# A change to a kernel

A Trainium2 kernel in raw Bass. Each change is traced through the code before it is run; then its result is given, and at the end why.

## The inputs

From the reference program:

~~~python
D_MODEL = 1024
BATCH = 1
SEQ = 512
DEPTH = 1
CHUNK = 64
BAND_PREV = 8
BAND = (BAND_PREV + 1) * CHUNK
REL_CLIP = 256
N_REL = REL_CLIP + CHUNK
W_A = D_MODEL // 2
HEAD_A = 64
H_A = W_A // HEAD_A
W_B = D_MODEL // 2
HEAD_B = 64
H_B = W_B // HEAD_B
DECAY_LORA = 64
A_LORA = 64
GATE_LORA = 128
D_FF = 4 * D_MODEL
ATT_COLS = 3 * W_A
RWKV_COLS = 3 * W_B + DECAY_LORA + A_LORA + GATE_LORA
GATE_COLS = 2 * D_MODEL
IN_COLS = ATT_COLS + RWKV_COLS + GATE_COLS
RMS_EPS = 1e-6
GN_EPS = HEAD_B * 1e-5
NEG_INF = -1e30
DEPTH_2 = 2
N_EVEN = (DEPTH_2 + 1) // 2
N_ODD = DEPTH_2 // 2
MIX_WIDTH = D_MODEL
HALF = MIX_WIDTH // 2
ML_HEADS = 4
ML_HD = HALF // ML_HEADS
ML_CHUNK = 64
FOX_HEADS = 8
FOX_HD = HALF // FOX_HEADS
FOX_QBLOCK = 128
SSM_HEADDIM = 64
SSM_HEADS = HALF // SSM_HEADDIM
SSM_GROUPS = 2
SSM_HPG = SSM_HEADS // SSM_GROUPS
SSM_STATE = 128
SSM_CONV = 4
SSM_CHUNK = 128
SSM_CONV_CH = HALF + 2 * SSM_GROUPS * SSM_STATE
POOL_WINDOWS = (2, 4, 8, 16)
FFN_CONV = 3
def setup_inputs(seed=0):
    out = dict(first_inputs(seed))
    for name, value in second_inputs(seed + 1).items():
        if name != "x":
            out[name + "_2"] = value
    return out
def setup_inputs(seed=0):
    import zlib
    import numpy as np
    out = dict(_drawn_inputs(seed))
    spreads = {}
    factors = {'ev_ml_norm_2': 8.0,
     'od_conv_b_2': 8.0,
     'od_d_skip_2': 8.0,
     'od_ssm_norm_2': 8.0,
     'od_pool_b_2': 8.0,
     'od_pool_scale_2': 2.824,
     'ffn_conv_b_2': 6.562}
    for name, (base, spread) in spreads.items():
        noise = np.random.default_rng([zlib.crc32(name.encode()), seed]).standard_normal(out[name].shape)
        drawn = base * np.exp(spread * noise) if base else spread * noise
        out[name] = __import__('jax').numpy.asarray(drawn.astype(out[name].dtype))
    for name, factor in factors.items():
        out[name] = (out[name] * factor).astype(out[name].dtype)
    return out
~~~

## The kernel

This version passes the check below. Parts that the changes do not touch are left out, as marked.

~~~python
from contextlib import ExitStack
import numpy as np
import concourse.bass as bass
from concourse import mybir
F32 = mybir.dt.float32
F32R = mybir.dt.float32r
BF16 = mybir.dt.bfloat16
I32 = mybir.dt.int32
ALU = mybir.AluOpType
ACT = mybir.ActivationFunctionType
AX_X = mybir.AxisListType.X
# ... lines 12 to 17 stand in the diff
KH = HALF // P
HEADS = 8
HD = 64
ML_HEADS = 4
# ... lines 22 to 25 left out
FF2 = 2816 // P
NEG = -1e30
RMS_EPS = 1e-6
LN_EPS = 1e-5
GN_EPS = HD * 1e-5
# ... lines 31 to 42 left out
               ("tile", 6), ("tile", 7), ("tile", 12), ("tile", 13), ("tile", 14), ("tile", 15)
               ) + tuple(("out", m) for m in range(8))
# ... lines 45 to 50 stand in the diff
WORK = 50
VECTORS = [("pre_mix_g", 8), ("gate_bias", 16), ("shift_mu", 14), ("w0", 4), ("a0", 4), ("k_k", 4),
# ... lines 53 to 67 left out
    at, out = 0, {}
# ... lines 69 to 72 left out
class Signal:
    def __init__(self, sem):
        self.sem, self.base = sem, 0
    def at(self, n):
        return self.base + n
    def close(self, n):
        self.base += n
class Chain:
    def __init__(self, sem):
        self.sem, self.n = sem, 0
    def mark(self, ins):
        self.n += 1
        ins.then_inc(self.sem, 1)
        return self.n
    def link(self, eng, ins):
        eng.wait_ge(self.sem, self.mark(ins))
class Weights:
    def __init__(self, raw, split, landed, high_done, low_done, unit_used, source, n_units):
        self.raw, self.split, self.landed, self.source, self.n_units = raw, split, landed, source, n_units
        self.high_done, self.low_done, self.unit_used = high_done, low_done, unit_used
        self.block, self.loaded, self.highs, self.lows, self.used = 0, 0, 0, 0, 0
        self.release = []
    def take(self, pe):
        unit, i = divmod(self.block, UNIT)
# ... lines 97 to 100 left out
    def free(self, ins, signal=None, n=0):
        if self.block % UNIT == 0:
            if signal is None:
                self.used += 1
                ins.then_inc(self.unit_used, 1)
                self.release.append((self.unit_used, self.used))
            else:
                self.release.append((signal.sem, signal.at(n)))
    def ahead(self):
        return min(self.n_units, len(self.release) + SPLIT - 1)
    def load(self, sp, upto=None):
# ... lines 112 to 117 left out
    def round_high(self, act, scalar, upto=None):
        while self.highs < (self.ahead() if upto is None else min(self.ahead(), upto)):
            u = self.highs
            act.wait_ge(self.landed[u % RING], 16 * (u // RING + 1))
            if u >= SPLIT:
                act.wait_ge(*self.release[u - SPLIT])
            scalar.activation(self.split[:, u % SPLIT, 0, :], self.raw[:, u % RING, :],
                              ACT.Copy).then_inc(self.high_done, 1)
            self.highs += 1
    def subtract_low(self, pool, gpsimd, upto=None):
        while self.lows < (self.ahead() if upto is None else min(self.ahead(), upto)):
            u = self.lows
            pool.wait_ge(self.high_done, u + 1)
            gpsimd.tensor_tensor(self.split[:, u % SPLIT, 1, :], self.raw[:, u % RING, :],
                                 self.split[:, u % SPLIT, 0, :].bitcast(F32), ALU.subtract
# ... lines 133 to 138 stand in the diff
        self.high, self.ready = high, ready
    def count(self, signal):
        return sum(n for sig, n in self.counts if sig is signal)
    def close(self):
        for signal, n in self.counts:
            signal.close(n)
def network(nc, x_t, vectors, constants, rel_rev, stream, bias_line, bias_rows, gate_rows, out_t):
    n_units = stream.shape[0]
    ctx = ExitStack()
    with ctx:
        def sb(name, shape, dt=F32):
            return ctx.enter_context(nc.sbuf_tensor(name, shape, dt))
        def sem(name):
            return ctx.enter_context(nc.semaphore(name))
# ... lines 153 to 155 left out
        xs = sb("x_split", [P, 2, KD, T], F32R)
# ... lines 157 to 165 left out
        hidden2 = split_over("hidden2_split", 0, FF2)
# ... lines 167 to 170 left out
        first_high = half_over("first_high", 43, 1)
        mean_weights = nc.alloc_sbuf_tensor_at("mean_weights", [P, P], F32R, offset=arena_at + 44 * T * 4)
# ... lines 173 to 177 left out
        col = sb("col", [P, 128])
# ... lines 179 to 183 left out
        def v(name, i=0, n=1, rows=P):
            a = vec_cols[name][0] + i
            return vec[0:rows, a:a + n]
# ... lines 187 to 189 left out
        ident = c("ident")
        eps_of = {RMS_EPS: c("eps", 0, 1), LN_EPS: c("eps", 1, 1), GN_EPS: c("eps", 2, 1)}
        one = ones[:, 0:1]
        dve_chain = Chain(sem("dve_chain"))
# ... lines 194 to 200 left out
        wts = Weights(raw_units, split_units, [sem(f"unit_landed_{i}") for i in range(RING)], sem("unit_high"),
                      sem("unit_low"), sem("unit_used"), stream, n_units)
        tile_ready = Signal(sem("tile_ready"))
        tile_read = Signal(sem("tile_read"))
# ... lines 205 to 213 left out
        pe_out = Signal(sem("pe_out"))
        pe_out2 = Signal(sem("pe_out2"))
        pe_out3 = Signal(sem("pe_out3"))
        score_out = Signal(sem("score_out"))
        ready_out = Signal(sem("ready_out"))
        zero_out = Signal(sem("zero_out"))
        dma_out = Signal(sem("dma_out"))
        norm_pe = Signal(sem("norm_pe"))
        norm_act = Signal(sem("norm_act"))
        norm_dve = Signal(sem("norm_dve"))
        norm_pool = Signal(sem("norm_pool"))
# ... lines 225 to 230 stand in the diff
            return ps[rows, b, a:a + n]
        def tok(k, c0, n=P):
            return slice(c0 * P, c0 * P + n)
        def half(hh):
            return slice(HD * (hh % 2), HD * (hh % 2) + HD)
        def split_product(pe, out, n_k, rhs, signal, n, ready=None, shift=None):
            for k in range(n_k):
                if ready is not None:
                    ready(pe, k)
                high, low = wts.take(pe)
                last = k == n_k - 1
# ... lines 242 to 248 left out
        def first_products(pe, rhs, before):
            unit = wts.block // UNIT
# ... lines 251 to 259 left out
            def low_part(m, i):
                k = before.order[i]
                high, _ = weights(m, k)
# ... lines 263 to 270 left out
            for m in range(AT_FIRST):
                for i in range(UNIT - APART, UNIT):
# ... lines 273 to 275 left out
                    if m == 0:
                        before.ready(pe, before.order[i])
                    ins = low_part(m, i)
# ... lines 279 to 291 stand in the diff
                    pe.wait_ge(prior.sem, prior.at(m - 3))
                split_product(pe, bank(m % 4), n_k, rhs, tile_ready, m + 1, late if m == AT_FIRST else None)
                if beside is not None:
                    beside(pe, m)
        def weight_programs(block, act=True, before=None):
            u0 = wts.lows
            @block.sync
            def _(sp):
# ... lines 300 to 307 stand in the diff
                @block.scalar
                def _(a):
                    wts.round_high(a, S)
        def of(t):
            return lambda half, k: t[:, half, k, :]
        def nothing(engine):
            pass
        def xt(t):
            return x[:, t, :]
        def wt(a):
            return lambda t: w[:, a + t, :]
        SQ_SUM, X_SUM, SQ, NEG_MEAN = 46, 47, 48, 45
        LAST_SQ = SQ + (KD - 1) % 2
        FACTOR, MEAN, SUMS, SPREAD_MEAN = 7, 6, 5, 4
        def column_sums(pe, b, a, tiles):
            for i in range(NT):
                for j, tile in enumerate(tiles):
                    ins = TE.matmul(bank(b, a + i, 1), tile[:, tok(0, i)], one, start=(j == 0),
                                    stop=(j == len(tiles) - 1))
            ins.then_inc(norm_pe.sem, 1)
        def spread_columns(pe, b, at):
            for i in range(NT):
                ins = TE.matmul(bank(b, i * P, P), col[:, at + i:at + i + 1].to_broadcast([P, P]), ident,
                                start=True, stop=True)
            ins.then_inc(norm_pe.sem, 1)
# ... lines 333 to 340 left out
        def factor_dve(dve, n_act):
            dve.wait_ge(norm_act.sem, norm_act.at(n_act))
            V.reciprocal(col[:, 8:12], col[:, 8:12]).then_inc(norm_dve.sem, 1)
        def root_after_linear(act, eps, n_dve):
            act.wait_ge(norm_dve.sem, norm_dve.at(n_dve))
            S.activation(col[:, 8:12], col[:, 4:8], ACT.Sqrt, bias=eps_of[eps]).then_inc(norm_act.sem, 1)
# ... lines 347 to 361 left out
        def in_pairs(dve, first, second):
            marks = []
            for t in range(KD + 1):
                if t < KD:
                    marks.append(dve_chain.mark(first(t)))
                if t >= 1:
                    dve.wait_ge(dve_chain.sem, marks[t - 1])
                    second(t - 1)
        def subtract_low(eng, src, t, sig):
            eng.tensor_tensor(xs[:, 1, t, :], src, xs[:, 0, t, :].bitcast(F32), ALU.subtract).then_inc(sig.sem, 1)
# ... lines 372 to 374 left out
            def scaled(t):
                return V.scalar_tensor_tensor(w[:, y0 + t, :], w[:, y0 + t, :], v(gain, t), bank(FACTOR), ALU.mult,
                                              ALU.mult)
# ... lines 378 to 380 left out
        def post_mix_pre_ffn():
            scaled, added = add_normed(0, "post_mix_g")
            def act(a):
                root_after_linear(a, RMS_EPS, 1)
                for t in range(KD):
                    a.wait_ge(norm_dve.sem, norm_dve.at(t + 3))
                    S.activation(xs[:, 0, t, :], xt(t), ACT.Identity, scale=v("pre_ffn_g", t)).then_inc(norm_high.sem, 1)
                    S.activation(w[:, FFN_SQUARES + t, :], xt(t), ACT.Square).then_inc(norm_act.sem, 1)
# ... lines 389 to 403 left out
            return Before(pe=squares_after_linear, act=act, dve=dve, pool=nothing, high=high_scaled,
                          ready=lambda p, t: p.wait_ge(norm_low.sem, norm_low.at(t + 1)),
                          counts=((norm_pe, 3), (norm_act, KD + 1), (norm_dve, KD + 2), (norm_high, KD),
                                  (norm_low, KD)))
        def post_ffn():
            scaled, added = add_normed(36, "post_ffn_g")
            def act(a):
                root_after_linear(a, RMS_EPS, 1)
                for t in range(KD):
                    a.wait_ge(norm_dve.sem, norm_dve.at(t + 3))
                    S.activation(xs[:, 0, t, :], xt(t), ACT.Copy).then_inc(norm_high.sem, 1)
            def dve(d):
                mean_square_dve(d)
                d.wait_ge(norm_pe.sem, norm_pe.at(3))
                in_pairs(d, scaled, added)
            def pool(p):
                for t in range(KD):
                    p.wait_ge(norm_high.sem, norm_high.at(t + 1))
                    subtract_low(G, xt(t), t, norm_low2)
            return Before(pe=squares_after_linear, act=act, dve=dve, pool=pool, high=high_scaled,
                          ready=lambda p, t: p.wait_ge(norm_low2.sem, norm_low2.at(t + 1)),
                          counts=((norm_pe, 3), (norm_act, 1), (norm_dve, KD + 2), (norm_high, KD), (norm_low2, KD)))
        def layer_norm(name, layer, split=True):
            def pe(p):
                p.wait_ge(norm_dve.sem, norm_dve.at(-1))
                column_sums(p, SUMS, 4, (w[:, SQ_SUM, :],))
                p.wait_ge(norm_dve.sem, norm_dve.at(0))
                column_sums(p, MEAN, 4, (w[:, X_SUM, :],))
                p.wait_ge(norm_act.sem, norm_act.at(0))
                column_sums(p, FACTOR, 4, (w[:, LAST_SQ, :],))
                p.wait_ge(norm_dve.sem, norm_dve.at(1))
                spread_columns(p, SPREAD_MEAN, 0)
                p.wait_ge(norm_dve.sem, norm_dve.at(3))
                spread_columns(p, FACTOR, 8)
            def act(a):
                root_after_linear(a, LN_EPS, 2)
                for t in range(KD):
                    b = v(name + "_b", KD * layer + t)
                    a.wait_ge(norm_dve.sem, norm_dve.at(t + 4))
                    if split:
                        S.activation(xs[:, 0, t, :], xt(t), ACT.Identity, bias=b).then_inc(norm_high.sem, 1)
                    S.activation(xt(t), xt(t), ACT.Identity, bias=b).then_inc(norm_act.sem, 1)
            def dve(d):
                mean, var = col[:, 0:4], col[:, 4:8]
                d.wait_ge(norm_pe.sem, norm_pe.at(2))
                V.tensor_scalar(mean, bank(MEAN, 4, 4), -1.0 / D, None, ALU.mult).then_inc(norm_dve.sem, 1)
                d.wait_ge(norm_dve.sem, norm_dve.at(1))
                dve_chain.link(d, V.scalar_tensor_tensor(var, bank(MEAN, 4, 4), -1.0 / D, mean, ALU.mult, ALU.mult))
                dve_chain.link(d, V.scalar_tensor_tensor(var, bank(SUMS, 4, 4), 1.0 / D, var, ALU.mult, ALU.subtract))
                d.wait_ge(norm_pe.sem, norm_pe.at(3))
                dve_chain.link(d, V.scalar_tensor_tensor(var, bank(FACTOR, 4, 4), 1.0 / D, var, ALU.mult, ALU.add))
                V.tensor_scalar(var, var, 0.0, None, ALU.max).then_inc(norm_dve.sem, 1)
                factor_dve(d, 1)
                def centred(t):
                    if t == 0:
                        d.wait_ge(norm_pe.sem, norm_pe.at(4))
                    return V.tensor_tensor(xt(t), xt(t), bank(SPREAD_MEAN), ALU.add)
                def scaled(t):
                    if t == 0:
                        d.wait_ge(norm_pe.sem, norm_pe.at(5))
                    V.scalar_tensor_tensor(xt(t), xt(t), v(name + "_g", KD * layer + t), bank(FACTOR), ALU.mult,
                                           ALU.mult).then_inc(norm_dve.sem, 1)
                in_pairs(d, centred, scaled)
            def pool(p):
                for t in range(KD):
                    p.wait_ge(norm_act.sem, norm_act.at(t + 2))
                    p.wait_ge(norm_high.sem, norm_high.at(t + 1))
                    subtract_low(G, xt(t), t, norm_low2)
            counts = ((norm_pe, 5), (norm_act, 1 + KD), (norm_dve, 3 + KD))
# ... lines 473 to 478 stand in the diff
            def pe(p):
                p.wait_ge(norm_act.sem, norm_act.at(4))
                factor_pe(p, [w[:, SQS + t, :] for t in range(4)])
            def act(a):
                def high(t):
                    S.activation(dst[:, 0, t, :], w[:, YS + t, :], ACT.Copy).then_inc(norm_high.sem, 1)
                for t in range(4):
                    a.wait_ge(dve_out2.sem, dve_out2.at(t + 1))
                    S.activation(w[:, SQS + t, :], w[:, YS + t, :], ACT.Square).then_inc(norm_act.sem, 1)
# ... lines 488 to 495 left out
            def dve(d):
                def low(t, n):
# ... lines 498 to 505 left out
                    V.scalar_tensor_tensor(w[:, YS + t, :], w[:, YS + t, :], v("ssm_norm", t), bank(FACTOR), ALU.mult,
                                           ALU.mult).then_inc(norm_dve.sem, 1)
# ... lines 508 to 515 left out
            def ready(p, t):
                p.wait_ge(norm_low.sem, norm_low.at(place(t)))
# ... lines 518 to 521 left out
        def to_token_major(jobs, read, scaled=None):
# ... lines 523 to 590 left out
        def stage_qkv():
            N, SPARE, FACTOR_AT = 12, (48, 3), 49
            SQS = (28, 29, 30, 31, 3, 4, 5, 6)
# ... lines 594 to 652 left out
                def high(t):
                    act.wait_ge(x_landed[t // 2], 16)
                    S.activation(raw_split[:, 0, t, :], xt(t), ACT.Identity,
                                 scale=v("pre_mix_g", t)).then_inc(norm_high.sem, 1)
                def square(t):
                    S.activation(w[:, SQS[t], :], xt(t), ACT.Square).then_inc(norm_act.sem, 1)
# ... lines 659 to 1461 left out
        def stage_merge():
            GA, MG = 24, 28
            SQS = 38
# ... lines 1465 to 1572 left out
            def _(dve):
# ... lines 1574 to 1600 left out
                for m in range(KD):
# ... lines 1602 to 1612 left out
                    V.tensor_tensor(merged_split[:, 1, m, :], mg, merged_split[:, 0, m, :].bitcast(F32),
                                    ALU.subtract).then_inc(low_out.sem, 1)
# ... lines 1615 to 1623 left out
            high_out.close(KD)
# ... lines 1625 to 1631 stand in the diff
            shift = 1 if centre else 0
# ... lines 1633 to 1638 stand in the diff
                    p.wait_ge(tile_read.sem, tile_read.at(1))
                    TE.matmul(bank(FACTOR), w[:, NEG_MEAN, 0:P], xt(0), start=True,
                              stop=True).then_inc(norm_pe.sem, 1)
                if before is not None:
                    before.pe(pe)
                    first_products(pe, src, before)
# ... lines 1645 to 1651 stand in the diff
                                      stop=True).then_inc(norm_pe.sem, 1)
# ... lines 1653 to 1656 left out
                    else:
# ... lines 1658 to 1663 stand in the diff
                if before is not None:
# ... lines 1665 to 1671 stand in the diff
                        S.activation(first_high[:, 0, :], xt(0), ACT.Copy).then_inc(side_act.sem, 1)
                    for t in () if sums is None or m == 0 else (0, 1) if m == 1 else (m,):
# ... lines 1674 to 1677 left out
                        if t >= 2:
                            act.wait_ge(norm_dve.sem, squares_added(t - 2))
                        S.activation(w[:, SQ + t % 2, :], out(t), ACT.Square).then_inc(norm_act.sem, 1)
            @block.vector
            def _(dve):
                def add_square(k):
# ... lines 1684 to 1686 left out
                    dve.wait_ge(norm_dve.sem, squares_added(k))
                if centre:
                    dve_chain.link(dve, V.memset(w[:, NEG_MEAN, 0:P], -1.0 / P))
                if scaled:
                    V.tensor_copy(mean_weights[:, :], w[:, NEG_MEAN, 0:P]).then_inc(dve_out2.sem, 1)
                if before is not None:
                    before.dve(dve)
                for m in range(KD):
                    if centre and m >= 1 and not scaled:
                        dve_chain.link(dve, V.scalar_tensor_tensor(xt(m), xt(m), ALPHA, bank(FACTOR), ALU.mult,
# ... lines 1697 to 1702 stand in the diff
                    elif mode == "copy":
                        ins = V.tensor_copy(out(m), bank(m % 4))
                    else:
                        ins = V.tensor_tensor(out(m), out(m), bank(m % 4), ALU.add)
                    ins.then_inc(tile_read.sem, 1)
                    if centre and m == 0:
                        dve.wait_ge(norm_pe.sem, norm_pe.at(pe0 + 1))
                        V.tensor_tensor(xt(0), xt(0), bank(FACTOR), ALU.add).then_inc(norm_dve.sem, 1)
                    if centre and m >= 1:
# ... lines 1712 to 1717 left out
                        else:
# ... lines 1719 to 1729 stand in the diff
                side_act.close(1)
                dve_out2.close(1)
            if before is not None:
                before.close()
        FFN_SQUARES, FFN_FACTOR = 8, 44
        def stage_relu2_up(before=None, prior=None):
            n_tiles = FF1 // 2
            RL, SQ = 32, 34
            u0 = wts.block // UNIT
            factor = w[:, FFN_FACTOR, :]
# ... lines 1740 to 1809 left out
        ROWS = 28
        ML_PARTS, FORGET_PARTS = ROWS + 4, ROWS + 5
# ... lines 1812 to 1933 left out
        def stage_even_mix():
# ... lines 1935 to 1937 left out
            VF, VM, SQUARES, SPREAD_TILE = 40, 36, 30, 34
# ... lines 1939 to 2263 left out
                def root(i):
                    act.wait_ge(var_out.sem, var_out.at(i + 1))
                    S.activation(col[:, 12:12 + ML_HEADS], col[:, 8:8 + ML_HEADS], ACT.Sqrt, scale=1.0 / P,
                                 bias=eps_of[LN_EPS]).then_inc(side_act.sem, 1)
# ... lines 2268 to 2339 left out
            norm_high.close(2 * NT)
            norm_low.close(NT)
            norm_low2.close(NT)
# ... lines 2343 to 2349 stand in the diff
            weight_programs(block, act=False, before=before)
            def taps(m):
                ch = layer * 132 + (m % 2) * FF2 + m // 2
                return [v("ffn_w", ch + 44 * i) for i in range(3)]
            @block.scalar
            def _(act):
                def gate(j):
                    act.wait_ge(tile_read.sem, tile_read.at(2 * j + 2))
                    S.activation(w[:, y0 + 4 + j % 2, :], w[:, y0 + (2 * j + 1) % 4, :], ACT.Sigmoid
# ... lines 2359 to 2365 stand in the diff
                    act.wait_ge(tile_ready.sem, tile_ready.at(m + 1))
                    if m >= 4:
                        act.wait_ge(low_out.sem, low_out.at((m - 4) // 2 + 1))
                    S.activation(w[:, y0 + m % 4, :], bank(m % 4), ACT.Identity, scale=taps(m)[2],
                                 bias=v("ffn_b", layer * 44 + (m % 2) * FF2 + m // 2)).then_inc(act_out.sem, 1)
# ... lines 2371 to 2406 left out
        XTK, YS, PO = 16, 20, 24
# ... lines 2408 to 2414 stand in the diff
                if m == 1:
                    for k in range(KD):
                        ins = TE.matmul(ps[0:8, 4, :], v("od_dt", 8 * k, 8), xt(k), start=(k == 0), stop=(k == KD - 1))
# ... lines 2418 to 2459 left out
            def pool_mean(dve, g):
                win, u = WINDOWS[g], w[:, PL + g, :]
                a, b = w[:, PO + g, :], w[:, 28 + g, :]
                src, s = u, 1
                while s < win:
# ... lines 2465 to 2467 left out
                    src, s = dst, 2 * s
                V.tensor_scalar(src[:, 16:T], src[:, 16:T], 1.0 / win, None, ALU.mult)
                dve_chain.link(dve, V.tensor_tensor(src[:, 0:16], src[:, 0:16], c("inv_count", 16 * g, 16), ALU.mult))
                V.tensor_tensor(a, src, u, ALU.subtract).then_inc(dve_out.sem, 1)
# ... lines 2472 to 2477 left out
            def _(pe):
                product(pe, 16, KD, of(xs), tile_read, before, dt_pe)
# ... lines 2480 to 2486 stand in the diff
                    dt_act(act, n)
                    if m >= 12:
                        continue
                    i = gated.index(m)
                    if m >= 4:
                        act.wait_ge(tile_ready.sem, tile_ready.at(n + 1))
                        S.activation(w[:, m, :], bank(n % 4), ACT.Identity, scale=v("conv_w", 24 + m - 4),
                                     bias=v("conv_b", m - 4)).then_inc(act_out.sem, 1)
# ... lines 2495 to 2533 left out
        def stage_ssd():
# ... lines 2535 to 2592 left out
            tile_ready.close(n_items)
            pe_out.close(n_items)
# ... lines 2595 to 2604 stand in the diff
            @block.vector
            def _(dve):
# ... lines 2607 to 2618 stand in the diff
            ("band", stage_band),
            ("rwkv_in", stage_rwkv_in),
# ... lines 2621 to 2624 left out
            ("down_a", lambda: stage_linear(FF1 // 2, of(hidden1), "copy", wt(36))),
            ("up_b", lambda: stage_relu2_up(prior=tile_read)),
            ("down_b", lambda: stage_linear(FF1 // 2, of(hidden1), "add", wt(36), sums="squares")),
            ("even_in", stage_even_in),
            ("even_mix", stage_even_mix),
# ... lines 2630 to 2643 stand in the diff
            for _, run in steps:
                run()
        assert wts.block == n_units * UNIT, (wts.block, n_units * UNIT)
# ... lines 2647 to 2677 left out
        at, k = cols[name]
# ... lines 2679 to 2695 left out
    put("ssm_norm", tiled(a["od_ssm_norm_2"]))
# ... lines 2697 to 2717 left out
        at, k = cols[name]
# ... lines 2719 to 2735 left out
def kernel(**inputs):
# ... lines 2737 to 2750 left out
    rows = nc.dram_tensor("bias_rows", (HEADS, P * (DIAG_PAD + 1)), F32, kind="Internal").ap()
    gates = nc.dram_tensor("gate_rows", (len(EARLY_GATES), P, T), F32, kind="Internal").ap()
    out = nc.dram_tensor("out_t", (D, T), F32, kind="ExternalOutput").ap()
# ... lines 2754 to 2756 left out
~~~

## The check

Each version is built for the chip and then run in the instruction-level simulator with its race detector on. The run must end, and the outputs must be finite and agree with the reference within bounds. A version can fail by a data race, a semaphore race, a deadlock, NaN or inf, wrong values, a read of memory that it has not written, or a refusal by the build. The simulator fills memory that was never written with NaN and refuses most reads of bytes that still belong to an earlier tile.

## Change 1, to the kernel above

~~~diff
--- before.py
+++ after.py
@@ -12,6 +12,7 @@
 P = 128
 T = 512
 NT = T // P
+TH = T // 2
 D = 1024
 KD = D // P
 HALF = D // 2
@@ -45,6 +46,7 @@
 EVEN_ORDER = [m for kind, m in EVEN_FIRST + EVEN_BESIDE if kind == "tile"]
 LEVELS = 7
 AT_FIRST, APART = 3, 2
+BY_HALVES = 2
 UNIT = 8
 RING = 3
 SPLIT = 3
@@ -133,6 +135,7 @@
                                  ).then_inc(self.low_done, 1)
             self.lows += 1
 class Before:
+    halves = False
     def __init__(self, pe, act, dve, pool, high, ready, counts, order=tuple(range(KD))):
         self.order = order
         self.pe, self.act, self.dve, self.pool, self.counts = pe, act, dve, pool, counts
@@ -225,6 +228,7 @@
         norm_high = Signal(sem("norm_high"))
         norm_low = Signal(sem("norm_low"))
         norm_low2 = Signal(sem("norm_low2"))
+        seam_pe, seam_act, seam_dve = Signal(sem("seam_pe")), Signal(sem("seam_act")), Signal(sem("seam_dve"))
         side_pe, side_act, side_dve = Signal(sem("side_pe")), Signal(sem("side_act")), Signal(sem("side_dve"))
         V, S, TE, G = nc.vector, nc.scalar, nc.tensor, nc.gpsimd
         def bank(b, a=0, n=T, rows=slice(0, P)):
@@ -279,13 +283,44 @@
                 wts.block += UNIT
                 wts.free(ins, tile_ready, m + 1)
                 ins.then_inc(tile_ready.sem, 1)
+        def tokens(h):
+            return slice(h * TH, (h + 1) * TH)
+        def first_halves(pe, rhs, seam):
+            unit = wts.block // UNIT
+            def one_block(m, h, k):
+                if k == 0 and h == 0:
+                    pe.wait_ge(wts.low_done, unit + m + 1)
+                high, low = (wts.split[:, (unit + m) % SPLIT, part, k * P:(k + 1) * P] for part in range(2))
+                out = bank(m, h * TH, TH)
+                TE.matmul(out, high, rhs(0, k)[:, tokens(h)], start=(k == 0), stop=False)
+                TE.matmul(out, low, rhs(0, k)[:, tokens(h)], start=False, stop=False)
+                seam.ready(pe, h, k)
+                return TE.matmul(out, high, rhs(1, k)[:, tokens(h)], start=False, stop=(k == UNIT - 1))
+            for k in range(UNIT):
+                seam.high(pe, 0, k)
+                for m in range(BY_HALVES):
+                    one_block(m, 0, k)
+                if k == 2:
+                    seam.sums(pe, 1)
+                if k == 6:
+                    seam.spread(pe, 1)
+            for k in range(UNIT):
+                seam.high(pe, 1, k)
+                last = [one_block(m, 1, k) for m in range(BY_HALVES)]
+            for m in range(BY_HALVES):
+                wts.block += UNIT
+                wts.free(last[m], tile_ready, m + 1)
+                last[m].then_inc(tile_ready.sem, 1)
         def product(pe, n_tiles, n_k, rhs, read, before=None, beside=None, prior=None, late=None):
             if before is not None:
                 before.pe(pe)
-                first_products(pe, rhs, before)
+                if before.halves:
+                    first_halves(pe, rhs, before)
+                else:
+                    first_products(pe, rhs, before)
                 if beside is not None:
                     beside(pe, 1)
-            for m in range(0 if before is None else AT_FIRST, n_tiles):
+            for m in range(0 if before is None else BY_HALVES if before.halves else AT_FIRST, n_tiles):
                 if m >= 4:
                     pe.wait_ge(read.sem, read.at(m - 3))
                 elif prior is not None:
@@ -300,8 +335,9 @@
                 wts.load(sp)
             @block.gpsimd
             def _(pool):
+                if before is not None and not before.halves:
+                    wts.subtract_low(pool, G, u0 + 1)
                 if before is not None:
-                    wts.subtract_low(pool, G, u0 + 1)
                     before.pool(pool)
                 wts.subtract_low(pool, G)
             if act:
@@ -473,6 +509,128 @@
             return Before(pe=pe, act=act, dve=dve, pool=pool, high=high_scaled,
                           ready=lambda p, t: p.wait_ge(norm_low2.sem, norm_low2.at(t + 1)),
                           counts=counts + ((norm_high, KD), (norm_low2, KD)) if split else counts)
+        SUMS_OF, SPREAD_OF = (SUMS, MEAN), (SPREAD_MEAN, FACTOR)
+        class LayerNorm:
+            halves = True
+            READ_A, SUM_A, VAR_A, ROOT_A, READ_B, SUM_B, VAR_B, ROOT_B = range(1, 9)
+            def __init__(self, name, layer, split=True):
+                self.name, self.layer, self.split, self.spread_a = name, layer, split, False
+            def sums_before(self, pe):
+                for i in range(NT):
+                    TE.matmul(bank(SUMS_OF[i // 2], 2 + i % 2, 1), w[:, SQ_SUM, tok(0, i)], one, start=True, stop=True)
+            def sums(self, pe, h):
+                b = SUMS_OF[h]
+                for j, (signal, n, tile) in enumerate(((seam_act, 2 * h + 1, LAST_SQ),
+                                                       (seam_dve, 4 * h + self.SUM_A, X_SUM))):
+                    pe.wait_ge(signal.sem, signal.at(n))
+                    for i in range(2):
+                        ins = TE.matmul(bank(b, 4 * (1 - j) + i, 1), w[:, tile, tok(0, 2 * h + i)], one, start=True,
+                                        stop=True)
+                ins.then_inc(seam_pe.sem, 1)
+            def spread(self, pe, h):
+                if h == 0 and self.spread_a:
+                    return
+                self.spread_a = True
+                pe.wait_ge(seam_dve.sem, seam_dve.at(4 * h + self.ROOT_A))
+                for j, at in enumerate((0, 8)):
+                    for i in range(2):
+                        c0 = at + 2 * h + i
+                        ins = TE.matmul(bank(SPREAD_OF[h], (2 * j + i) * P, P), col[:, c0:c0 + 1].to_broadcast([P, P]),
+                                        ident, start=True, stop=True)
+                ins.then_inc(seam_pe.sem, 1)
+            def pe(self, pe):
+                self.spread(pe, 0)
+            def high(self, pe, h, k):
+                pe.wait_ge(norm_high.sem, norm_high.at(h * KD + k + 1))
+            def ready(self, pe, h, k):
+                pe.wait_ge(norm_low2.sem, norm_low2.at(h * KD + k + 1))
+            def square(self, act, h):
+                act.wait_ge(seam_dve.sem, seam_dve.at(4 * h + self.READ_A))
+                S.activation(w[:, LAST_SQ, tokens(h)], x[:, KD - 1, tokens(h)], ACT.Square).then_inc(seam_act.sem, 1)
+            def act(self, act):
+                u0 = self.unit
+                def root(h):
+                    at = slice(2 * h, 2 * h + 2)
+                    act.wait_ge(seam_dve.sem, seam_dve.at(4 * h + self.VAR_A))
+                    S.activation(col[:, 8:12][:, at], col[:, 4:8][:, at], ACT.Sqrt, bias=eps_of[LN_EPS]
+                                 ).then_inc(seam_act.sem, 1)
+                def tile(h, t):
+                    b, xh = v(self.name + "_b", KD * self.layer + t), x[:, t, tokens(h)]
+                    act.wait_ge(norm_dve.sem, norm_dve.at(h * KD + t + 1))
+                    if self.split:
+                        S.activation(xs[:, 0, t, tokens(h)], xh, ACT.Identity, bias=b).then_inc(norm_high.sem, 1)
+                    S.activation(xh, xh, ACT.Identity, bias=b).then_inc(norm_act.sem, 1)
+                root(0)
+                wts.round_high(act, S, u0 + 2)
+                for t in range(KD):
+                    tile(0, t)
+                    if t == 2:
+                        self.square(act, 1)
+                    if t == 4:
+                        root(1)
+                wts.round_high(act, S, u0 + 3)
+                for t in range(KD):
+                    tile(1, t)
+            def dve(self, dve):
+                def variance(h):
+                    at, b = slice(2 * h, 2 * h + 2), SUMS_OF[h]
+                    mean, var = col[:, 0:4][:, at], col[:, 4:8][:, at]
+                    dve.wait_ge(seam_pe.sem, seam_pe.at(2 * h + 1))
+                    dve_chain.link(dve, V.tensor_scalar(mean, bank(b, 0, 2), -1.0 / D, None, ALU.mult))
+                    dve_chain.link(dve, V.scalar_tensor_tensor(var, bank(b, 0, 2), -1.0 / D, mean, ALU.mult, ALU.mult))
+                    dve_chain.link(dve, V.scalar_tensor_tensor(var, bank(b, 2, 2), 1.0 / D, var, ALU.mult,
+                                                               ALU.subtract))
+                    dve_chain.link(dve, V.scalar_tensor_tensor(var, bank(b, 4, 2), 1.0 / D, var, ALU.mult, ALU.add))
+                    V.tensor_scalar(var, var, 0.0, None, ALU.max).then_inc(seam_dve.sem, 1)
+                def factor(h):
+                    at = col[:, 8 + 2 * h:10 + 2 * h]
+                    dve.wait_ge(seam_act.sem, seam_act.at(2 * h + 2))
+                    V.reciprocal(at, at).then_inc(seam_dve.sem, 1)
+                def centred(h, t):
+                    if t == 0:
+                        dve.wait_ge(seam_pe.sem, seam_pe.at(2 * h + 2))
+                    xh = x[:, t, tokens(h)]
+                    return dve_chain.mark(V.tensor_tensor(xh, xh, bank(SPREAD_OF[h], 0, TH), ALU.add))
+                def scaled(h, t):
+                    xh = x[:, t, tokens(h)]
+                    V.scalar_tensor_tensor(xh, xh, v(self.name + "_g", KD * self.layer + t), bank(SPREAD_OF[h], TH, TH),
+                                           ALU.mult, ALU.mult).then_inc(norm_dve.sem, 1)
+                def tiles(h, first, last):
+                    marks = []
+                    for t in range(first, last + 1):
+                        if t < last:
+                            marks.append(centred(h, t))
+                        if t > first:
+                            dve.wait_ge(dve_chain.sem, marks[t - 1 - first])
+                            scaled(h, t - 1)
+                variance(0)
+                factor(0)
+                tiles(0, 0, 3)
+                self.residual(dve, 1)
+                tiles(0, 3, 5)
+                variance(1)
+                tiles(0, 5, 6)
+                factor(1)
+                tiles(0, 6, KD)
+                tiles(1, 0, KD)
+            def pool(self, pool):
+                for h in range(2):
+                    for t in range(KD):
+                        if h == 1 and t == 4:
+                            wts.subtract_low(pool, G, self.unit + 3)
+                        pool.wait_ge(norm_act.sem, norm_act.at(h * KD + t + 1))
+                        pool.wait_ge(norm_high.sem, norm_high.at(h * KD + t + 1))
+                        G.tensor_tensor(xs[:, 1, t, tokens(h)], x[:, t, tokens(h)],
+                                        xs[:, 0, t, tokens(h)].bitcast(F32), ALU.subtract).then_inc(norm_low2.sem, 1)
+            def close(self):
+                seam_pe.close(4)
+                seam_act.close(4)
+                seam_dve.close(8)
+                norm_dve.close(2 * KD)
+                norm_act.close(2 * KD)
+                if self.split:
+                    norm_high.close(2 * KD)
+                    norm_low2.close(2 * KD)
         def ssm_norm():
             SQS = 28
             dst = odd_split
@@ -1625,7 +1783,7 @@
         def split_ready(pe, k):
             pe.wait_ge(low_out.sem, low_out.at(k + 1))
         def stage_linear(n_k, src, mode, out=None, sums=None, before=None, prior=tile_read, scaled=False,
-                         ready=split_ready):
+                         ready=split_ready, seam=None):
             centre = sums == "both"
             out = xt if mode == "residual" else out
             block0, u0 = wts.block, wts.highs
@@ -1633,6 +1791,44 @@
             pe0, act0, dve0 = (0 if before is None else before.count(sig) for sig in (norm_pe, norm_act, norm_dve))
             def squares_added(k):
                 return norm_dve.at(dve0 + max(k, 1) + shift)
+            whole = KD if seam is None else KD - 1
+            def last_by_halves(pe):
+                base = wts.block
+                for h in range(2):
+                    b = bank(3 - h, h * TH, TH)
+                    for k in range(n_k):
+                        unit, i = divmod(base + k, UNIT)
+                        if h == 0 and (k == 0 or i == 0):
+                            pe.wait_ge(wts.low_done, unit + 1)
+                        high, low = (wts.split[:, unit % SPLIT, part, i * P:(i + 1) * P] for part in range(2))
+                        last = k == n_k - 1
+                        TE.matmul(b, high, src(0, k)[:, tokens(h)], start=(k == 0), stop=False)
+                        TE.matmul(b, high, src(1, k)[:, tokens(h)], start=False, stop=False)
+                        ins = TE.matmul(b, low, src(0, k)[:, tokens(h)], start=False, stop=last and not scaled)
+                        if h == 1:
+                            wts.block += 1
+                            wts.free(ins, tile_ready if last else None, KD + 1)
+                        if h == 0 and k == n_k // 2:
+                            pe.wait_ge(norm_dve.sem, squares_added(KD - 2))
+                            seam.sums_before(pe)
+                        if h == 1 and k == min(4, n_k - 1):
+                            seam.sums(pe, 0)
+                        if h == 1 and k == 11:
+                            seam.spread(pe, 0)
+                    if scaled:
+                        ins = TE.matmul(b, mean_weights[:, :], first_high[:, 0, tokens(h)], start=False, stop=True)
+                    ins.then_inc(tile_ready.sem, 1)
+            if seam is not None:
+                ready_at = [tile_ready.at(KD + h) for h in range(2)]
+                def residual(dve, h):
+                    xh = x[:, KD - 1, tokens(h)]
+                    dve.wait_ge(tile_ready.sem, ready_at[h])
+                    V.tensor_tensor(xh, xh, bank(3 - h, h * TH, TH), ALU.add).then_inc(seam_dve.sem, 1)
+                    dve.wait_ge(seam_dve.sem, seam_dve.at(4 * h + seam.READ_A))
+                    V.tensor_tensor(w[:, X_SUM, tokens(h)], w[:, X_SUM, tokens(h)], xh, ALU.add
+                                    ).then_inc(seam_dve.sem, 1)
+                seam.residual = residual
+                seam.unit = (block0 + KD * n_k) // UNIT
             @block.tensor
             def _(pe):
                 def first_mean(p):
@@ -1645,7 +1841,7 @@
                 def shift(p, out):
                     p.wait_ge(side_act.sem, side_act.at(1))
                     return TE.matmul(out, mean_weights[:, :], first_high[:, 0, :], start=False, stop=True)
-                for m in range(0 if before is None else AT_FIRST, KD):
+                for m in range(0 if before is None else AT_FIRST, whole):
                     if m == (2 if before is None else AT_FIRST) and centre:
                         if scaled:
                             TE.matmul(bank(FACTOR), mean_weights[:, :], first_high[:, 0, :], start=True,
@@ -1658,6 +1854,9 @@
                         pe.wait_ge(prior.sem, prior.at(m - 3))
                     split_product(pe, bank(m % 4), n_k, src, tile_ready, m + 1, ready if m == 0 else None,
                                   shift if m and scaled else None)
+                if seam is not None:
+                    pe.wait_ge(tile_read.sem, tile_read.at(KD - 4))
+                    last_by_halves(pe)
             weight_programs(block, act=False, before=before)
             @block.scalar
             def _(act):
@@ -1665,7 +1864,14 @@
                     wts.round_high(act, S, u0 + 1)
                     before.act(act)
                 for m in range(KD):
-                    wts.round_high(act, S, (block0 + (m + 1) * n_k) // UNIT + SPLIT)
+                    upto = (block0 + (m + 1) * n_k) // UNIT + SPLIT
+                    if seam is not None and m >= whole - 1:
+                        upto = min(upto, seam.unit)
+                    wts.round_high(act, S, upto)
+                    if m == whole:
+                        act.wait_ge(norm_dve.sem, squares_added(m - 2))
+                        seam.square(act, 0)
+                        continue
                     if m == 0 and scaled:
                         act.wait_ge(dve_out2.sem, dve_out2.at(1))
                         act.wait_ge(tile_read.sem, tile_read.at(1))
@@ -1697,6 +1903,9 @@
                                                                    ALU.add))
                     if sums is not None and m >= 2:
                         add_square(m - 1)
+                    if m == whole:
+                        seam.residual(dve, 0)
+                        continue
                     dve.wait_ge(tile_ready.sem, tile_ready.at(m + 1))
                     if mode == "residual" and m == 0 and not scaled:
                         ins = V.scalar_tensor_tensor(xt(m), xt(m), ALPHA, bank(m % 4), ALU.mult, ALU.add)
@@ -1719,11 +1928,11 @@
                             ins.then_inc(norm_dve.sem, 1)
             if before is None and ready is split_ready:
                 low_out.close(n_k)
-            tile_ready.close(KD)
-            tile_read.close(KD)
+            tile_ready.close(2 * KD - whole)
+            tile_read.close(whole)
             if sums is not None:
-                norm_act.close(KD)
-                norm_dve.close(KD - 2 + 2 * shift)
+                norm_act.close(whole)
+                norm_dve.close(KD - 2 + (2 * shift if seam is None else shift))
             if centre:
                 norm_pe.close(1)
             if scaled:
@@ -2343,7 +2552,7 @@
         def stage_conv_ffn_up(layer):
             y0 = 2 * FF2
             u0 = wts.block // UNIT
-            before = layer_norm("ln1", layer)
+            before = ln1[layer]
             @block.tensor
             def _(pe):
                 product(pe, 2 * FF2, KD, of(xs), tile_read, before)
@@ -2359,7 +2568,8 @@
                                  ).then_inc(act_out2.sem, 1)
                     act.wait_ge(dve_out.sem, dve_out.at(j + 1))
                     S.activation(hidden2[:, 0, j, :], w[:, y0 + 2 * j % 4, :], ACT.Copy).then_inc(high_out.sem, 1)
-                wts.round_high(act, S, u0 + SPLIT)
+                if not before.halves:
+                    wts.round_high(act, S, u0 + SPLIT)
                 before.act(act)
                 for m in range(2 * FF2):
                     wts.round_high(act, S, u0 + m + SPLIT)
@@ -2408,7 +2618,7 @@
         def stage_odd_in():
             y0 = 46
             u0 = wts.block // UNIT
-            before = layer_norm("ln2", 0)
+            before = ln2[0]
             dt, tmp, acs, ncs = (w[0:8, ROWS2 + i, :] for i in range(4))
             decay = col[0:8, 12:13]
             def dt_pe(pe, m):
@@ -2480,7 +2690,6 @@
             weight_programs(block, act=False, before=before)
             @block.scalar
             def _(act):
-                wts.round_high(act, S, u0 + SPLIT)
                 before.act(act)
                 for n, m in enumerate(ODD_ORDER):
                     wts.round_high(act, S, u0 + n + SPLIT)
@@ -2595,10 +2804,12 @@
             act_out.close(n_items)
             dve_out.close(n_items)
         def stage_last():
-            last = layer_norm("ln2", 1, split=False)
+            last = ln2[1]
             @block.tensor
             def _(pe):
                 last.pe(pe)
+                last.sums(pe, 1)
+                last.spread(pe, 1)
             @block.scalar
             def _(act):
                 last.act(act)
@@ -2607,12 +2818,15 @@
                 last.dve(dve)
             @block.sync
             def _(sp):
-                for t in range(KD):
-                    sp.wait_ge(norm_act.sem, norm_act.at(t + 2))
-                    sp.dma_start(out_t[t * P:(t + 1) * P], x[:, t, :]).then_inc(dma_out.sem, 16)
-                sp.wait_ge(dma_out.sem, dma_out.at(16 * KD))
+                for h in range(2):
+                    for t in range(KD):
+                        sp.wait_ge(norm_act.sem, norm_act.at(h * KD + t + 1))
+                        sp.dma_start(out_t[t * P:(t + 1) * P, tokens(h)], x[:, t, tokens(h)]).then_inc(dma_out.sem, 16)
+                sp.wait_ge(dma_out.sem, dma_out.at(2 * 16 * KD))
             last.close()
-            dma_out.close(16 * KD)
+            dma_out.close(2 * 16 * KD)
+        ln1 = [layer_norm("ln1", 0), LayerNorm("ln1", 1)]
+        ln2 = [LayerNorm("ln2", layer, split=layer == 0) for layer in range(2)]
         steps = [
             ("inputs", stage_inputs),
             ("qkv", stage_qkv),
@@ -2630,14 +2844,14 @@
             ("even_out", lambda: stage_linear(KH, mlstm_half, "residual", sums="both", scaled=True,
                                               ready=lambda pe, k: pe.wait_ge(norm_low.sem, norm_low.at(0)))),
             ("ffn_up_0", lambda: stage_conv_ffn_up(0)),
-            ("ffn_down_0", lambda: stage_linear(FF2, of(hidden2), "residual", sums="both")),
+            ("ffn_down_0", lambda: stage_linear(FF2, of(hidden2), "residual", sums="both", seam=ln2[0])),
             ("odd_in", stage_odd_in),
             ("x_tok", lambda: to_token_major([(XS, XTK)], tile_read, scaled=lambda i: col[:, 16 + 8 * i:24 + 8 * i])),
             ("ssd", stage_ssd),
             ("odd_out", lambda: stage_linear(KD, of(odd_split), "residual", sums="both",
-                                             before=ssm_norm())),
+                                             before=ssm_norm(), seam=ln1[1])),
             ("ffn_up_1", lambda: stage_conv_ffn_up(1)),
-            ("ffn_down_1", lambda: stage_linear(FF2, of(hidden2), "residual", sums="both")),
+            ("ffn_down_1", lambda: stage_linear(FF2, of(hidden2), "residual", sums="both", seam=ln2[1])),
             ("last", stage_last),
         ]
         with nc.Block() as block:
~~~

### Trace

1. Hunks in order.
- Constants `TH = 256` and `BY_HALVES = 2`. `Before.halves = False`. Semaphores `seam_pe/act/dve`.
- `first_halves`: banks 0 and 1, two weight units, by token halves. `product` now starts at m=2 for such a seam. `weight_programs` drops the early `subtract_low` for it.
- Class `LayerNorm`: banks 5/6 for sums, 4/7 for spreads, `col` 0-11, and x and xs by halves.
- `stage_linear(seam=...)`: tile 7 goes to bank 3 columns 0-255 and bank 2 columns 256-511. Rounding is capped at `seam.unit`, and the close counts change.
- `stage_conv_ffn_up`, `stage_odd_in` and `stage_last` take the new objects. Output DMAs go by halves. Three steps gain `seam=`.

2. Is bank 2 free for h=1 of tile 7? Tile 6 sits there, and the only new wait on reads is `tile_read.at(KD - 4)`, that is 4, which covers bank 3 alone. Before h=1, at `h == 0 and k == n_k // 2`, PE waits `squares_added(KD - 2)` = dve0+7. That count comes from `add_square(6)`, which needs ACT's square of tile 6, made from tile 6 after its `tile_read`. So DVE has left bank 2, and banks 0 and 1 also.

3. Counts in the linear stage. `tile_ready` gains 7, then one per half: 9 = `2 * KD - whole`. `tile_read` is 7 and `norm_act` 7 (squares 0-6). `norm_dve` is 1 for tile 0 plus `add_square` 1..6 = 7, matching `KD - 2 + shift`. `ready_at` = 8, 9 is fixed before the close. The release `tile_ready.at(KD + 1)` is 9, the h=1 increment.

4. Weight slots, n_k=22. With block0 as zero, tile 7 holds blocks 154..175, units 19, 20, 21: exactly the three split slots, all kept for both halves. Can unit 21 be rounded? ACT at m=6 has `upto` 19+3=22 and needs release[18], blocks 144..151 inside tile 6, so PE has it before h=0. Releases 19 and 20 come only in h=1, at k=5 and k=13; 21 rides `tile_ready`. The cap of 22 keeps ACT from blocking on them at m=7 before `seam.square(act, 0)`.

5. n_k=8 (odd_out). At m=5 `upto` is 6+3=9, above `seam.unit` = 8, and the cap begins only at m=6. Does that stop ACT too early? Unit 8 needs release[5], the end of tile 5, which ACT's work at m=5 awaits anyway. No cycle. Units 9 and 10 come in `LayerNorm.act` and need tiles 6 and 7.

6. First half's cycle check. PE h=1 k=4 calls `sums(pe, 0)`: waits `seam_act` 1 and `seam_dve` 2. DVE `residual(0)` gives `seam_dve` 1 and 2 after `tile_ready` 8; ACT's square gives `seam_act` 1. `seam_pe` becomes 1, `variance(0)` gives 3, root gives `seam_act` 2, reciprocal gives 4, and `spread` gives `seam_pe` 2. For n_k=22 the spread is at k=11; ACT issues `root(0)` before `round_high(act, S, u0 + 2)`, whose unit 23 needs release[20] at k=13, later on PE. Had the rounding come first, PE would have stuck at k=11; the order closes that. For n_k=8, k never reaches 11, and `before.pe` makes the spread; `spread_a` prevents a second one.

7. Second half's cycle check. DVE does `tiles(0,0,3)`, giving `norm_dve` 3, then `residual(1)` on `tile_ready` 9, giving `seam_dve` 5, 6. ACT after tile (0,2) squares: `seam_act` 3. PE after k=2 sums on 3 and 6: `seam_pe` 3. DVE `tiles(0,3,5)`, then `variance(1)` gives 7; ACT after tile (0,4) makes `root(1)` = 4. DVE does tile 5, `factor(1)` gives 8, then tiles 6, 7. PE after k=6 spreads: `seam_pe` 4; k=6 needs tile (0,6), which DVE makes without awaiting this spread. Then `tiles(1,...)`. No loop.

8. Who makes lows of units unit and unit+1, now that the early call is gone? `ahead()` is release count + 2, so the previous stage's closing `wts.subtract_low(pool, G)` already queues both, waiting for ACT's rounds. ACT rounds them after `root(0)` and before its first tile, so GpSimd reaches `before.pool` in time. Unit+2 is rounded between halves and subtracted before (1,4); PE needs it only at m=2.

9. PSUM bits. In `first_halves`, h=1 at k=0 sets `start` in banks 0 and 1, where columns 0-255 are finished. The Trainium skill's PSUM page says such a start clears a bank's bits but not its data, so those sums survive. The two m groups use separate banks. Sums and spreads are single-matmul groups on disjoint columns.

10. Bank sharing across engines. DVE reads 3 while PE writes 2; reads 5 after `seam_pe` 1; reads 4 while PE writes 0, 1, 2, 6, 7. `od_dt` rewrites bank 4 only after PE has waited `norm_low2` 16, later than every half-0 read. Bank 7's older readers precede `seam_dve` 8.

11. Arithmetic. Mean is -s/D, var is q/D - (s/D)² + last/D, clamped. `SQ_SUM` holds tiles 0-6 and `LAST_SQ` tile 7, with tok columns 2h+i matching `col` columns. LAST_SQ is tile 49, last used by square 5; ACT waits `squares_added(5)`. Spread columns 0-255 are mean, 256-511 factor, as `centred` and `scaled` read.

12. In-place x. DVE rewrites tiles after all squares; `residual` follows the linked ALPHA product. Its X_SUM update follows tile 6's update, whose wait is left out. ACT writes xs from x before adding bias to x; GpSimd waits for both. xs is not the source of ffn_down, and in odd_out writes start after both halves finish. Whatever odd_in's DVE does before `before.dve` is left out.

13. Last stage. `split=False` skips norm_high and no pool runs; output half (h,t) waits norm_act h*8+t+1, and later DVE writes touch the other half. The final 256 equals 16 DMAs of 16. Closes match: seam 4/4/8, norms 16.

14. Forecast: no fault is reached in the printed lines. The riskiest access is the half-1 write to bank 2, closed by `pe.wait_ge(norm_dve.sem, squares_added(KD - 2))`. The remaining doubt lies in unprinted neighbours; a pass is expected.

Verdict before the run: it passes the check (chance of passing: 83 in 100).

### Result

The version passed the check. It also gave the right result on a Trainium2 chip.

## Why change 1 passed

A near version deadlocked:

~~~text
DeadlockException: Deadlock detected!
simulate(): machine quiescent with 45 timeline(s) still parked — deadlock:
  core 0 I-11632: parked on SemWait { wait: SyncWait { sync_type: semaphore, id: 152, ant_name: Some("seam_dve"), wait_mode: sem_ge_imm, wait_value: Some(4), wait_reg: None }, receive_overhead_ns: 29 }
  core 0 I-12943: parked on SemWait { wait: SyncWait { sync_type: semaphore, id: 123, ant_name: Some("unit_low"), wait_mode: sem_ge_imm, wait_value: Some(161), wait_reg: None }, receive_overhead_ns: 0 }
[cut]
~~~

From that version to this one (the hunks that bear on the fault; 8 others are left out):

~~~diff
--- before.py
+++ after.py
@@ -1764,7 +1812,7 @@
                             pe.wait_ge(norm_dve.sem, squares_added(KD - 2))
                             seam.sums_before(pe)
-                        if h == 1 and k == 4:
+                        if h == 1 and k == min(4, n_k - 1):
                             seam.sums(pe, 0)
-                        if h == 1 and k == 13:
+                        if h == 1 and k == 11:
                             seam.spread(pe, 0)
                     if scaled:
@@ -2776,5 +2826,5 @@
             last.close()
             dma_out.close(2 * 16 * KD)
-        ln1 = [LayerNorm("ln1", layer) for layer in range(2)]
+        ln1 = [layer_norm("ln1", 0), LayerNorm("ln1", 1)]
         ln2 = [LayerNorm("ln2", layer, split=layer == 0) for layer in range(2)]
         steps = [
@@ -2793,6 +2843,5 @@
             ("even_mix", stage_even_mix),
             ("even_out", lambda: stage_linear(KH, mlstm_half, "residual", sums="both", scaled=True,
-                                              ready=lambda pe, k: pe.wait_ge(norm_low.sem, norm_low.at(0)),
-                                              seam=ln1[0])),
+                                              ready=lambda pe, k: pe.wait_ge(norm_low.sem, norm_low.at(0)))),
             ("ffn_up_0", lambda: stage_conv_ffn_up(0)),
             ("ffn_down_0", lambda: stage_linear(FF2, of(hidden2), "residual", sums="both", seam=ln2[0])),
~~~

The seam could most easily break where the last tile's second half must make the first half's sums. `last_by_halves` calls `seam.sums(pe, 0)` at `k == min(4, n_k - 1)`. That gives `seam_pe` 1, which `variance(0)` awaits before `seam_dve` can reach 3 and `factor(0)` bring it to 4. The three seams have `n_k` 22, 8 and 22, so the call is always made. Where k never reaches 11, `before.pe` makes the spread.

The near version put `seam=ln1[0]` on `even_out`, where `n_k` is KH = 4. Its test was `k == 4`, while k ends at 3, so the sums were never issued and `seam_dve` stayed at 2. The spread's `k == 13` was out of reach as well, so the next stage's `before.pe` waits for `ROOT_A`, 4. The message's wait for `seam_dve` 4 fits base 0, the first seam; that it is this wait is likely, since the message does not name the line. The wait for `unit_low` 161 is likely downstream. The passing version takes the seam off `even_out`, makes `ln1[0]` a `layer_norm`, and bounds k. With the seam gone from `even_out` that bound changes nothing here; either edit alone is not run.

The rule comes from the code: a wait needs an increment that is issued.

The trace in hindsight. Step 6 decided it: the chain from `sums(pe, 0)` through `seam_pe` 1 to `seam_dve` 4, and the spread left to `before.pe` at `n_k` 8. It did not ask what happens to the sums when `n_k` is under 5, nor notice that `even_out`, with 4, has no seam.

Step 12 is false in "DVE rewrites tiles after all squares". `self.square(act, 1)` comes after ACT's tile (0,2), so DVE has already rewritten half 0 of tiles 0 to 2. It is harmless: that square reads half 1 of tile 7. Step 8 is false for `odd_out` where it has ACT round both units after `root(0)`: by step 5 ACT already rounds the first of them, unit 8, at m=5, which is harmless because release[5] frees its slot.

Step 12 also rested on left-out lines, the X_SUM wait and the start of odd_in's DVE program; the passing run raised no race there.

To carry over. When a call that raises a semaphore is placed at a fixed trip of a loop whose length is a parameter, check that trip against every caller's length, and find who makes the call when it is out of reach.
